# A change to a kernel

A Trainium2 kernel in Tile. Each change is traced through the code before it is run; then its result is given, and at the end why.

## The inputs

From the reference program:

~~~python
D_MODEL = 2048
BATCH = 1
SEQ = 256
DEPTH = 1
POOL_WINDOWS = (2, 4, 8, 16)
N_POOL_GROUPS = len(POOL_WINDOWS)
POOL_WIDTH = D_MODEL // 2
POOL_GROUP = POOL_WIDTH // N_POOL_GROUPS
HEAD_DIM = 128
ATTN_WIDTH = D_MODEL // 2
ATTN_HEADS = ATTN_WIDTH // HEAD_DIM
MOBA_BLOCK = 256
MOBA_TOPK = 3
Q_CHUNK = 64
IN_PROJ_WIDTH = POOL_WIDTH + 3 * ATTN_WIDTH + 2 * D_MODEL
N_GROUPS = 4
EXPERTS_PER_GROUP = 4
N_EXPERTS = N_GROUPS * EXPERTS_PER_GROUP
EXPERT_TOPK = 2
D_EXPERT = D_MODEL // 2
RMS_EPS = 1e-6
NEG_INF = -1e30
kernel_name = "hybrid_pool_moba_hmoe_block"
_drawn_inputs = setup_inputs
def setup_inputs(seed: int = 0) -> dict:
    key = jax.random.key(seed)
    ks = jax.random.split(key, 18)
    f32 = jnp.float32
    L = DEPTH
    def nrm(k, shape, scale):
        return jax.random.normal(k, shape, f32) * scale
    return {
        "x": nrm(ks[0], (BATCH, SEQ, D_MODEL), 1.0),
        "norm_mix": 1.0 + nrm(ks[1], (L, D_MODEL), 0.02),
        "w_in": nrm(ks[2], (L, D_MODEL, IN_PROJ_WIDTH), D_MODEL ** -0.5),
        "w_pool": nrm(ks[3], (L, N_POOL_GROUPS, POOL_GROUP, POOL_GROUP), POOL_GROUP ** -0.5),
        "pool_scale": 1.0 + nrm(ks[4], (L, POOL_WIDTH), 0.02),
        "w_branch_pool": nrm(ks[5], (L, POOL_WIDTH, D_MODEL), POOL_WIDTH ** -0.5),
        "w_branch_attn": nrm(ks[6], (L, ATTN_WIDTH, D_MODEL), ATTN_WIDTH ** -0.5),
        "w_out": nrm(ks[7], (L, D_MODEL, D_MODEL), D_MODEL ** -0.5),
        "norm_ffn": 1.0 + nrm(ks[8], (L, D_MODEL), 0.02),
        "w_r_group": nrm(ks[9], (L, D_MODEL, N_GROUPS), D_MODEL ** -0.5),
        "b_r_group": nrm(ks[10], (L, N_GROUPS), 0.01),
        "w_r_expert": nrm(ks[11], (L, N_GROUPS, D_MODEL, EXPERTS_PER_GROUP), D_MODEL ** -0.5),
        "b_r_expert": nrm(ks[12], (L, N_GROUPS, EXPERTS_PER_GROUP), 0.01),
        "w_gate": nrm(ks[13], (L, N_EXPERTS, D_MODEL, D_EXPERT), D_MODEL ** -0.5),
        "w_up": nrm(ks[14], (L, N_EXPERTS, D_MODEL, D_EXPERT), D_MODEL ** -0.5),
        "w_down": nrm(ks[15], (L, N_EXPERTS, D_EXPERT, D_MODEL), D_EXPERT ** -0.5),
        "norm_final": 1.0 + nrm(ks[16], (D_MODEL,), 0.02),
    }
def setup_inputs(seed=0):
    import zlib
    import numpy as np
    out = dict(_drawn_inputs(seed))
    spreads = {}
    factors = {'norm_mix': 4.903,
     'pool_scale': 2.81,
     'norm_ffn': 7.661,
     'b_r_group': 27.344,
     'b_r_expert': 22.725,
     'norm_final': 24.525}
    for name, (base, spread) in spreads.items():
        noise = np.random.default_rng([zlib.crc32(name.encode()), seed]).standard_normal(out[name].shape)
        drawn = base * np.exp(spread * noise) if base else spread * noise
        out[name] = __import__('jax').numpy.asarray(drawn.astype(out[name].dtype))
    for name, factor in factors.items():
        out[name] = (out[name] * factor).astype(out[name].dtype)
    return out
~~~

## The kernel

This version passes the check below.

~~~python
import math
from contextlib import ExitStack
import numpy as np
import concourse.bass as bass
import concourse.tile as tile
from concourse import mybir
from concourse._compat import with_exitstack
from concourse.bass import ds
F32 = mybir.dt.float32
F32R = mybir.dt.float32r
I32 = mybir.dt.int32
U32 = mybir.dt.uint32
BF16 = mybir.dt.bfloat16
AF = mybir.ActivationFunctionType
ALU = mybir.AluOpType
AX = mybir.AxisListType
PSUM = bass.MemoryType.PSUM
P = 128
D = 2048
S = 256
NT = S // P
KD = D // P
PW = 1024
HD = 128
NH = 8
NE = 16
NG = 4
DE = 1024
WINDOWS = (2, 4, 8, 16)
EPS = 1e-6
CAP = 64
NP = NE // 2
BIG = 1e30
KC = 4
CH = KC * 512
NRAW, NXW, NLW = 2, 5, 2
RW = 32
NBUSY = 40
NWARM = 18
@with_exitstack
def block_kernel(ctx, tc, A):
    nc = tc.nc
    out = A["out"]
    pe, act, dve, pool, sp = nc.tensor, nc.scalar, nc.vector, nc.gpsimd, nc.sync
    const = ctx.enter_context(tc.tile_pool(name="const", bufs=1))
    acc = const.tile([P, NT, D], F32, name="acc")
    ident = const.tile([P, P], F32, name="ident")
    tri = const.tile([P, 2, P], BF16, name="tri")
    iota = const.tile([P, CAP + 1], F32, name="iota")
    sel4 = const.tile([P, RW], F32, name="sel4")
    gmix = const.tile([P, KD], F32, name="gmix")
    gffn = const.tile([P, KD], F32, name="gffn")
    pscale = const.tile([P, 8], F32, name="pscale")
    br = const.tile([P, RW], F32, name="br")
    st = const.tile([P, 64], F32, name="st")
    halfc = const.tile([P, 2], F32, name="halfc")
    posm = const.tile([P, NT, NE], F32, name="posm")
    W = const.tile([P, NT, NE], F32, name="W")
    ovf = const.tile([P, 1], I32, name="ovf")
    gfin = const.tile([KD, P], F32, name="gfin")
    wraw = ctx.enter_context(tc.tile_pool(name="wraw", bufs=NRAW))
    ps = ctx.enter_context(tc.tile_pool(name="ps", bufs=2, space=PSUM))
    def pmm(shape=(P, 512), **k):
        return ps.tile(list(shape), F32, name="mm", bufs=4, **k)
    def ptp(shape=(P, 512)):
        return ps.tile(list(shape), F32, name="tp", bufs=2)
    def psc(shape=(P, 512)):
        return ps.tile(list(shape), F32, name="sc", bufs=2)
    act.dma_start(out=gmix, in_=A["norm_mix"])
    pool.memset(halfc, -0.5)
    def sum_eps(ssq, v):
        dve.tensor_reduce(v, ssq, AX.X, ALU.add)
        dve.tensor_scalar(v, v, 1.0 / D, EPS, ALU.mult, ALU.add)
    def rms(part, v0, rstd, k):
        v, y, z = (st[:, c + k:c + k + 1] for c in (40, 42, 44))
        pool.tensor_scalar(v, part, 1.0 / D, v0, ALU.mult, ALU.add)
        pool.tensor_tensor(y, v, halfc[:, 0:1], ALU.pow)
        pool.tensor_tensor(z, y, y, ALU.mult)
        pool.tensor_tensor(z, z, v, ALU.mult)
        pool.tensor_scalar(z, z, -0.5, 1.5, ALU.mult, ALU.add)
        pool.tensor_tensor(rstd, y, z, ALU.mult)
    d16 = [ctx.enter_context(tc.tile_pool(name=f"d16{i}", bufs=1, side="right")) for i in range(2)]
    dense = ctx.enter_context(ExitStack())
    dw, dn = (dense.enter_context(tc.tile_pool(name=n, bufs=2, side="right")) for n in ("dw", "dn"))
    astack = ExitStack()
    atp = astack.enter_context(tc.tile_pool(name="atp", bufs=2, side="right"))
    xstack = ExitStack()
    xp = xstack.enter_context(tc.tile_pool(name="xp", bufs=1))
    xp.tile([P, 24], F32, name="shift")
    xh = xp.tile([P, KD, S], F32R, name="xh")
    xl = xp.tile([P, KD, S], F32R, name="xl")
    dist = atp.tile([P, 384], F32, name="dist", bufs=1)
    warm = atp.tile([P, 256], BF16, name="warm", bufs=1)
    dve.memset(warm, 1.0)
    wps = psc((P, 256))
    for _ in range(NWARM):
        pe.matmul(wps, warm[:, 0:P], warm, start=True, stop=True)
    wr = dn.tile([P, KD, RW], F32, name="wr", bufs=1)
    def home(i, name, dtype, shape):
        return d16[i].tile(list(shape), dtype, name=name, tag="home", bufs=1)
    acts = [home(i, f"act{i}", F32, (P, 2, D)) for i in range(2)]
    def act8(i, a, b):
        return acts[i // 2][:, i % 2, 0:a * b].rearrange("p (a b) -> p a b", b=b)
    def t2(name, shape=(P, 512), dtype=F32):
        return dn.tile(list(shape), dtype, name=name, tag="t2", bufs=4)
    def split_raw(src, raw, parts, also=None):
        n = CH // parts
        for i in range(parts):
            c = slice(i * n, (i + 1) * n)
            sp.dma_start(out=raw[:, c], in_=src[:, c])
        res = []
        for h in range(2):
            wh = dw.tile([P, CH // 2], F32R, name="wh", bufs=2)
            wl = dw.tile([P, CH // 2], F32R, name="wl", bufs=2)
            m = min(n, CH // 2)
            for i in range(CH // 2 // m):
                c = slice(i * m, (i + 1) * m)
                o = slice(h * CH // 2 + i * m, h * CH // 2 + (i + 1) * m)
                act.copy(wh[:, c], raw[:, o])
                if also is not None:
                    also(2 * h + i)
                dve.tensor_tensor(wl[:, c], raw[:, o], wh[:, c].bitcast(F32), ALU.subtract)
            res.append((wh.rearrange("p (k n) -> p k n", n=512), wl.rearrange("p (k n) -> p k n", n=512)))
        return res
    def project(src, nchunk, stat, before=None, loaded=None, parts=1, after=None, also=None):
        res = [pmm() for _ in range(NT)]
        K = nchunk * KC
        for c in range(nchunk):
            if before is not None:
                before(c)
            if c % 2 == 0:
                raw = wraw.tile([P, 2 * CH], F32, name="raw")
            halves = split_raw(src[c], raw[:, c % 2 * CH:(c % 2 + 1) * CH], parts, also if c == 0 else None)
            if loaded is not None:
                loaded(c)
            def high(ki, t):
                k = c * KC + ki
                w = halves[ki // 2][0][:, ki % 2]
                pe.matmul(res[t], stat(0, k, t), w, start=(k == 0), stop=False)
                pe.matmul(res[t], stat(1, k, t), w, start=False, stop=False)
            def low(ki, t):
                k = c * KC + ki
                pe.matmul(res[t], stat(0, k, t), halves[ki // 2][1][:, ki % 2], start=False, stop=(k == K - 1))
            if after is not None and c == nchunk - 1:
                for t in range(NT):
                    for h in range(2):
                        for f in (high, low):
                            for ki in range(2):
                                f(2 * h + ki, t)
                    after(res, t)
            else:
                for h in range(2):
                    for f in (high, low):
                        for ki in range(2):
                            for t in range(NT):
                                f(2 * h + ki, t)
        return res
    rstd = st[:, 2:4]
    xt = [act8(1 + i, 8, S) for i in range(2)]
    def turned(k):
        return xt[k // 8][:, k % 8]
    def load_xt(c, eng, cuts):
        i = 0
        for j in cuts:
            eng.dma_start(out=xt[c // 2][:, 4 * c % 8 + i:4 * c % 8 + j], in_=A["x_t"][c, :, i:j])
            i = j
    def split_x(c, ks=range(4)):
        for k in (4 * c + i for i in ks):
            act.activation(xh[:, k], turned(k), AF.Copy, scale=gmix[:, k:k + 1])
            dve.scalar_tensor_tensor(xl[:, k], turned(k), gmix[:, k:k + 1], xh[:, k].bitcast(F32),
                                     op0=ALU.mult, op1=ALU.subtract)
    def x_first(c):
        if c == 0:
            load_xt(0, act, (1, 2, 4))
    def x_next(c):
        if c + 1 < 4:
            load_xt(c + 1, sp, (4,))
            split_x(c + 1)
    def rows(c):
        if c < NT:
            sp.dma_start(out=acc[:, c], in_=A["x"][c])
    def row_norm():
        for t in range(NT):
            for c in range(4):
                junk = t2("junk")
                act.activation(junk, acc[:, t, c * 512:(c + 1) * 512], AF.Square,
                               accum_out=st[:, 8 + 4 * t + c:9 + 4 * t + c])
            sum_eps(st[:, 8 + 4 * t:11 + 4 * t], st[:, 48 + t:49 + t])
            rms(st[:, 11 + 4 * t:12 + 4 * t], st[:, 48 + t:49 + t], rstd[:, t:t + 1], t)
    def xstat(part, k, t):
        return (xl if part else xh)[:, k, t * P:(t + 1) * P]
    win = A["w_in"]
    def in_block(nb, **kw):
        return project([win[nb, c] for c in range(4)], 4, xstat, **kw)
    band = act8(3, 4, 384)
    u = act8(0, NT, PW)
    r0 = in_block(0, before=x_first, loaded=x_next, parts=4, also=lambda i: split_x(0, (i,)))
    r1 = in_block(1, loaded=rows)
    row_norm()
    for b, r in enumerate((r0, r1)):
        for t in range(NT):
            act.activation(u[:, t, b * 512:(b + 1) * 512], r[t], AF.Copy, scale=rstd[:, t:t + 1])
    wpool = act8(1, 8, 256)
    def tables(c):
        if c == 0:
            sp.dma_start(out=ident, in_=A["c_ident"])
            sp.dma_start(out=pscale, in_=A["pool_scale"])
            sp.dma_start(out=wpool, in_=A["w_pool"].rearrange("p g k n -> p (g k) n"))
            sp.dma_start(out=band, in_=A["c_band"])
        if c == 2:
            sp.dma_start(out=dist, in_=A["c_dist"])
            sp.dma_start(out=iota, in_=A["c_iota"])
            trif = t2("trif", (P, 2, P))
            sp.dma_start(out=trif, in_=A["c_tri"])
            pool.tensor_copy(tri, trif)
            sp.dma_start(out=sel4, in_=A["c_sel"])
            sp.dma_start(out=gffn, in_=A["norm_ffn"])
            sp.dma_start(out=gfin, in_=A["norm_final"])
            sp.dma_start(out=wr, in_=A["w_r"])
            sp.dma_start(out=br, in_=A["b_r"].partition_broadcast(P))
    yph = xp.tile([P, 8, S], F32R, name="yph")
    ypl = xp.tile([P, 8, S], F32R, name="ypl")
    def pooled(g):
        mx = t2("mx", (P, 2, S))
        for j in range(2):
            c = 2 * g + j
            pm = psc((P, S))
            pe.matmul(pm, u[:, 0, c * P:(c + 1) * P], band[:, g, 0:256], start=True, stop=False)
            pe.matmul(pm[:, P:S], u[:, 1, c * P:(c + 1) * P], band[:, g, 256:384], start=False, stop=True)
            act.copy(mx[:, j], pm)
        for j in range(2):
            c = 2 * g + j
            pm = psc((P, S))
            for kk in range(2):
                pe.matmul(pm, wpool[:, 2 * g + kk, j * P:(j + 1) * P], mx[:, kk], start=(kk == 0), stop=(kk == 1))
            act.activation(yph[:, c], pm, AF.Copy, scale=pscale[:, c:c + 1])
            dve.scalar_tensor_tensor(ypl[:, c], pm, pscale[:, c:c + 1], yph[:, c].bitcast(F32),
                                     op0=ALU.mult, op1=ALU.subtract)
    kT = act8(2, NH, S)
    v = act8(3, NT, PW)
    for dst, b0 in ((kT, 4), (None, 2)):
        for b in range(2):
            r = in_block(b0 + b, loaded=tables if b0 + b == 4 else None)
            if b0 + b == 4:
                for g in range(4):
                    pooled(g)
            if b0 == 2 and b == 0:
                dst = qT = act8(1, NH, S)
            elif b0 == 2:
                dst = qT
            for t in range(NT):
                tmp = t2("qk")
                act.activation(tmp, r[t], AF.Copy, scale=rstd[:, t:t + 1])
                tp = ptp((P, 4, P))
                for h in range(4):
                    pe.transpose(tp[:, h], tmp[:, h * P:(h + 1) * P], ident)
                dve.tensor_copy(dst[:, 4 * b:4 * b + 4, t * P:(t + 1) * P], tp)
    for b in range(2):
        r = in_block(6 + b)
        for t in range(NT):
            act.activation(v[:, t, b * 512:(b + 1) * 512], r[t], AF.Copy, scale=rstd[:, t:t + 1])
    oh = xp.tile([P, NH, S], F32R, name="oh")
    ol = xp.tile([P, NH, S], F32R, name="ol")
    scale = HD ** -0.5
    for h in range(NH):
        slope = 2.0 ** (-8.0 * (h + 1) / NH)
        sc = psc((P, 384))
        pe.matmul(sc[:, 0:P], qT[:, h, 0:P], kT[:, h, 0:P], start=True, stop=True)
        pe.matmul(sc[:, P:384], qT[:, h, P:S], kT[:, h, :], start=True, stop=True)
        a = atp.tile([P, 384], F32, name="att", bufs=3)
        dve.scalar_tensor_tensor(a, dist, -slope / scale, sc, op0=ALU.mult, op1=ALU.add)
        sm = atp.tile([P, 8], F32, name="sm", bufs=4)
        dve.tensor_reduce(sm[:, 0:1], a[:, 0:P], AX.X, ALU.max)
        dve.tensor_reduce(sm[:, 1:2], a[:, P:384], AX.X, ALU.max)
        dve.tensor_scalar(sm[:, 2:4], sm[:, 0:2], -scale, None, ALU.mult)
        act.activation(a[:, 0:P], a[:, 0:P], AF.Exp, bias=sm[:, 2:3], scale=scale, accum_out=sm[:, 4:5])
        act.activation(a[:, P:384], a[:, P:384], AF.Exp, bias=sm[:, 3:4], scale=scale, accum_out=sm[:, 5:6])
        dve.reciprocal(sm[:, 6:8], sm[:, 4:6])
        dve.tensor_scalar(a[:, 0:P], a[:, 0:P], sm[:, 6:7], None, ALU.mult)
        dve.tensor_scalar(a[:, P:384], a[:, P:384], sm[:, 7:8], None, ALU.mult)
        tp = ptp((P, 384))
        pe.transpose(tp[:, 0:P], a[:, 0:P], ident)
        pe.transpose(tp[:, P:S], a[:, P:S], ident)
        pe.transpose(tp[:, S:384], a[:, S:384], ident)
        pt = atp.tile([P, 384], F32, name="pt", bufs=2)
        act.copy(pt, tp)
        po = psc((P, S))
        pe.matmul(po, v[:, 0, h * HD:(h + 1) * HD], pt[:, 0:S], start=True, stop=False)
        pe.matmul(po[:, P:S], v[:, 1, h * HD:(h + 1) * HD], pt[:, S:384], start=False, stop=True)
        act.copy(oh[:, h], po)
        dve.tensor_tensor(ol[:, h], po, oh[:, h].bitcast(F32), ALU.subtract)
    astack.close()
    pool.tensor_tensor(wr, wr, gffn.unsqueeze(2).to_broadcast([P, KD, RW]), ALU.mult)
    mT2 = [home(i, f"mT{i}", F32R, (P, 2, 2, KC, S)) for i in range(2)]
    mT = [mT2[j // 2][:, j % 2] for j in range(4)]
    for j in range(4):
        gates = []
        for b0 in (8, 12):
            r = in_block(b0 + j)
            gs = []
            for t in range(NT):
                g_ = t2("gate")
                act.activation(g_, r[t], AF.Sigmoid, scale=rstd[:, t:t + 1])
                gs.append(g_)
            gates.append(gs)
        for bi, (wb, (hi, lo)) in enumerate(((A["w_bp"], (yph, ypl)), (A["w_ba"], (oh, ol)))):
            r = project([wb[j, c] for c in range(2)], 2,
                        lambda part, k, t: (lo if part else hi)[:, k, t * P:(t + 1) * P])
            for t in range(NT):
                dve.tensor_tensor(gates[bi][t], gates[bi][t], r[t], ALU.mult)
        for t in range(NT):
            dve.tensor_tensor(gates[0][t], gates[0][t], gates[1][t], ALU.add)
        for c in range(2):
            tp = ptp((P, 2, S))
            for i in range(2):
                for t in range(NT):
                    pe.transpose(tp[:, i, t * P:(t + 1) * P],
                                 gates[0][t][:, (2 * c + i) * P:(2 * c + i + 1) * P], ident)
            hi, lo = (mT[j][:, p_, 2 * c:2 * c + 2] for p_ in range(2))
            act.copy(hi, tp)
            dve.tensor_tensor(lo, tp, hi.bitcast(F32), ALU.subtract)
    xstack.close()
    moe = ctx.enter_context(ExitStack())
    w2p = moe.enter_context(tc.tile_pool(name="w2p", bufs=NXW, reuse_waits="tile"))
    W3 = ["w30", "w31"]
    ring = ["w2"] * NXW + ["w30"] + ["raw"] * NRAW + ["w31"]
    pools = {"w2": w2p, "raw": wraw}
    names = iter(["w2"] * NXW + ["w4", "w30", "raw", "raw", "w31", "w5"] + ring * 40)
    def slot(names):
        nm = next(names)
        if nm in W3:
            return home(W3.index(nm), nm, F32, (P, 2, CH))
        return pools[nm].tile([P, 2, CH], F32, name=nm)
    def order(get):
        for fh in range(2):
            for m in ("w_gate", "w_up"):
                for c in range(4):
                    yield get(m, fh, c)
        for nb in range(4):
            for c in range(2):
                yield get("w_down", nb, c)
    class Stream:
        def __init__(self, srcs, names, halved=0):
            self.srcs, self.names, self.halved, self.ready, self.n = list(srcs), names, halved, [], 0
        def load(self, count, eng=sp):
            for _ in range(count):
                t_, src = slot(self.names), self.srcs[self.n]
                self.n += 1
                n = 1 if self.n <= len(self.srcs) - self.halved else 2
                for h in range(n):
                    c = slice(h * CH // n, (h + 1) * CH // n)
                    eng.dma_start(out=t_[:, :, c], in_=src[..., c])
                self.ready.append(t_.rearrange("p e (k n) -> p e k n", k=KC))
        def take(self):
            if not self.ready:
                self.load(1)
            return self.ready.pop(0)
    main = Stream((s_ for p_ in range(NP) for s_ in order(lambda m, i, c: A[m][p_, i, c])), names, halved=1)
    r2 = st[:, 4:6]
    rt = moe.enter_context(tc.tile_pool(name="rt", bufs=1))
    L = rt.tile([P, NT, RW], F32, name="L")
    gm = rt.tile([P, NT, 8], F32, name="gm")
    gi = rt.tile([P, NT, 8], U32, name="gi")
    em = rt.tile([P, NT, NE], F32, name="em")
    e8 = rt.tile([P, NT, 8], F32, name="e8")
    ei = rt.tile([P, NT, 8], U32, name="ei")
    fi = rt.tile([P, NT, 4], F32, name="fi")
    sel = rt.tile([P, NT, 4], F32, name="sel")
    ex = rt.tile([P, NT, 4], F32, name="ex")
    sm = rt.tile([P, 8, NT], F32, name="rsm")
    M = rt.tile([P, NT, NE], BF16, name="M")
    lgs = dn.tile([P, NT, P], F32, name="lgs", bufs=1)
    def residual(res, t, nb):
        a = acc[:, t, nb * 512:(nb + 1) * 512]
        dve.tensor_tensor(a, a, res[t], ALU.add)
        junk = t2("junk")
        act.activation(junk, a, AF.Square, accum_out=st[:, 8 + 4 * t + nb:9 + 4 * t + nb])
        if nb == 2:
            sum_eps(st[:, 8 + 4 * t:11 + 4 * t], st[:, 48 + t:49 + t])
        if nb == 3:
            rms(st[:, 11 + 4 * t:12 + 4 * t], st[:, 48 + t:49 + t], r2[:, t:t + 1], t)
    def turn(t, nb):
        a = acc[:, t, nb * 512:(nb + 1) * 512]
        tp = ptp((P, 4, P))
        x2 = t2("x2", (P, 4, P))
        for i in range(4):
            pe.transpose(tp[:, i], a[:, i * P:(i + 1) * P], ident)
        act.copy(x2[:, 0:2], tp[:, 0:2])
        (dve.tensor_copy if nb == 3 else act.copy)(x2[:, 2:4], tp[:, 2:4])
        lg = psc((P, P))
        for i in range(4):
            pe.matmul(lg[i * RW:(i + 1) * RW], wr[:, 4 * nb + i], x2[:, i], start=True, stop=True)
        if nb == 0:
            dve.tensor_copy(lgs[:, t], lg)
        else:
            dve.tensor_tensor(lgs[:, t], lgs[:, t], lg, ALU.add)
    def logits(t):
        lgp = ptp((P, RW))
        pe.matmul(lgp, lgs[:, t], sel4, start=True, stop=True)
        dve.scalar_tensor_tensor(L[:, t], lgp, r2[:, t:t + 1], br, op0=ALU.mult, op1=ALU.add)
    def route(t):
        dve.max(gm[:, t], L[:, t, 0:8])
        dve.max_index(gi[:, t], gm[:, t], L[:, t, 0:8])
        dve.tensor_copy(fi[:, t, 0:1], gi[:, t, 0:1])
        dve.tensor_scalar(sel[:, t], iota[:, 0:4], fi[:, t, 0:1], -BIG, ALU.not_equal, ALU.mult)
        dve.tensor_tensor(em[:, t].rearrange("p (g e) -> p g e", e=4),
                          L[:, t, 8:24].rearrange("p (g e) -> p g e", e=4),
                          sel[:, t].unsqueeze(2).to_broadcast([P, 4, 4]), ALU.add)
        dve.max(e8[:, t], em[:, t])
        dve.max_index(ei[:, t], e8[:, t], em[:, t])
        dve.tensor_copy(fi[:, t, 1:3], ei[:, t, 0:2])
        dve.tensor_scalar(M[:, t], iota[:, 0:NE], fi[:, t, 1:2], None, ALU.is_equal)
        dve.scalar_tensor_tensor(M[:, t], iota[:, 0:NE], fi[:, t, 2:3], M[:, t], op0=ALU.is_equal, op1=ALU.add)
    def place(t):
        pp = psc((P, 512))
        for i in range(t + 1):
            pe.matmul(pp[:, 0:NE], tri[:, 0 if i == t else 1], M[:, i], start=(i == 0), stop=(i == t))
        dve.tensor_tensor(posm[:, t], pp[:, 0:NE], M[:, t], ALU.mult)
    w4stack = ExitStack()
    pools["w4"] = w4stack.enter_context(tc.tile_pool(name="w4", bufs=1, reuse_waits="tile"))
    busy = rt.tile([P, 256], BF16, name="busy")
    spare = []
    sums = [[f() for _ in range(NT)] for f in (psc, ptp, pmm, pmm)]
    early = {2: 2, 4: 1, 6: 1, 8: 1, 10: 1, 12: 1}
    for n in range(16):
        j, nb = n // 4, n % 4
        if n % 2 == 0:
            raw = wraw.tile([P, 2 * CH], F32, name="raw")
        halves = split_raw(A["w_out"][nb, j], raw[:, n % 2 * CH:(n % 2 + 1) * CH], 1)
        if n % 2 == 1:
            main.load(early.get(n - 1, 0))
        def product(part, low, ki, t):
            pe.matmul(sums[nb][t], mT[j][:, part, ki, t * P:(t + 1) * P], halves[ki // 2][low][:, ki % 2],
                      start=(j == 0 and ki == 0 and not (part or low)), stop=(j == 3 and ki == 3 and low == 1))
        def products(h, t):
            for part, low in ((0, 0), (1, 0), (0, 1)):
                for ki in (2 * h, 2 * h + 1):
                    product(part, low, ki, t)
        if n < 15:
            for h in range(2):
                if n < 14:
                    for ki in (2 * h, 2 * h + 1):
                        for t in range(NT):
                            product(0, 0, ki, t)
                            product(1, 0, ki, t)
                    for ki in (2 * h, 2 * h + 1):
                        for t in range(NT):
                            product(0, 1, ki, t)
                else:
                    for t in range(NT):
                        products(h, t)
                        turn(t, h)
            if j == 3:
                for t in range(NT):
                    residual(sums[nb], t, nb)
        else:
            for t in range(NT):
                for h in range(2):
                    products(h, t)
                    if t == 0:
                        turn(h, 2)
                residual(sums[nb], t, nb)
                turn(t, nb)
                logits(t)
                if t == 0:
                    act.copy(busy, acc[:, 0, 3 * 512:3 * 512 + 256])
                    spare.append(sums[nb][0])
    for f in (route, place):
        for t in range(NT):
            f(t)
    dense.close()
    main.load(3)
    mp = moe.enter_context(tc.tile_pool(name="mp", bufs=2, side="right", reuse_waits="tile"))
    w5stack = ExitStack()
    pools["w5"] = w5stack.enter_context(tc.tile_pool(name="w5", bufs=1, side="right", reuse_waits="tile"))
    main.load(1)
    def combine():
        dve.tensor_scalar(sm[:, 0], gm[:, :, 0], -1.0, None, ALU.mult)
        dve.tensor_tensor(sm[:, 2], e8[:, :, 1], e8[:, :, 0], ALU.subtract)
        for t in range(NT):
            act.activation(ex[:, t], L[:, t, 0:4], AF.Exp, bias=sm[:, 0, t:t + 1], accum_out=sm[:, 1, t:t + 1])
        act.activation(sm[:, 3], sm[:, 2], AF.Exp)
        dve.scalar_tensor_tensor(sm[:, 4], sm[:, 3], 1.0, sm[:, 1], op0=ALU.add, op1=ALU.mult)
        dve.reciprocal(sm[:, 5], sm[:, 4])
        dve.tensor_tensor(sm[:, 6], sm[:, 5], sm[:, 3], ALU.mult)
        for t in range(NT):
            dve.tensor_scalar(W[:, t], iota[:, 0:NE], fi[:, t, 1:2], sm[:, 5, t:t + 1], ALU.is_equal, ALU.mult)
            dve.tensor_scalar(em[:, t], iota[:, 0:NE], fi[:, t, 2:3], sm[:, 6, t:t + 1], ALU.is_equal, ALU.mult)
        dve.tensor_tensor(W, W, em, ALU.add)
        cnt = ptp((P, 512))
        for t in range(NT):
            pe.matmul(cnt[:, 0:NE], tri[:, 1], M[:, t], start=(t == 0), stop=(t == NT - 1))
        dve.tensor_reduce(sm[:, 7, 0:1], cnt[:, 0:NE], AX.X, ALU.max)
        dve.tensor_copy(ovf, sm[:, 7, 0:1])
    mp2 = None
    h2 = []
    def keep():
        w5stack.close()
        p_ = moe.enter_context(tc.tile_pool(name="h2p", bufs=1, side="right", reuse_waits="tile"))
        for t in range(NT):
            h2.append(p_.tile([P, D], F32, name=f"h2{t}"))
            for c in range(2):
                act.activation(h2[t][:, c * 1024:(c + 1) * 1024], acc[:, t, c * 1024:(c + 1) * 1024], AF.Copy,
                               scale=r2[:, t:t + 1])
    def experts(stream, pcol, wcols, base, first=False, done=None, ends=None):
        nonlocal mp2
        G = mp.tile([P, NT, P], F32, name="G", bufs=1)
        for t in range(NT):
            pc = pcol(t)
            if base:
                pcb = mp.tile([P, 2], F32, name="pcb", bufs=2)
                dve.tensor_scalar(pcb, pc, -float(base), None, ALU.add)
                pc = pcb
            dve.tensor_tensor(G[:, t].rearrange("p (e s) -> p e s", e=2),
                              iota[:, 1:].unsqueeze(1).to_broadcast([P, 2, CAP]),
                              pc.unsqueeze(2).to_broadcast([P, 2, CAP]), ALU.is_equal)
        xg = mp.tile([P, KD, P], F32, name="xg", bufs=1)
        Gs = G
        if first:
            Gs = mp.tile([P, NT, P], F32, name="scat", bufs=1)
            for t in range(NT):
                dve.tensor_scalar(Gs[:, t], G[:, t], r2[:, t:t + 1], None, ALU.mult)
        def tokens(t, k):
            return acc[:, t, k * P:(k + 1) * P] if first else h2[t][:, k * P:(k + 1) * P]
        def gather(g):
            tp = ptp((P, 2, P))
            for t in range(NT):
                for i in range(2):
                    k = 2 * g + i
                    pe.matmul(tp[:, i], tokens(t, k), Gs[:, t], start=(t == 0 and i == 0),
                              stop=(t == NT - 1 and i == 1))
            dve.tensor_tensor(xg[:, 2 * g:2 * g + 2], tp,
                              gffn[:, 2 * g:2 * g + 2].unsqueeze(2).to_broadcast([P, 2, P]), ALU.mult)
        def mac(dst, lhs, k0, first, last, meanwhile=None):
            ws = stream.take()
            for ki in range(KC):
                if meanwhile is not None and ki % 2 == 0:
                    meanwhile((k0 + ki) // 2)
                for e in range(2):
                    pe.matmul(dst[e * CAP:(e + 1) * CAP], lhs[:, k0 + ki, e * CAP:(e + 1) * CAP], ws[:, e, ki],
                              start=(first and ki == 0), stop=(last and ki == KC - 1))
        def gather_next(g):
            for n in ((1,), (), (2, 3), (4,), (5,), (6,), (7,), ())[g]:
                gather(n)
        gather(0)
        for fh in range(2):
            pa, pu = pmm(), pmm()
            for dst in (pa, pu):
                for c in range(4):
                    mac(dst, xg, 4 * c, c == 0, c == 3, gather_next if fh == 0 and dst is pa else None)
                    if first and fh == 0 and dst is pa and c == 0:
                        for _ in range(NBUSY):
                            pe.matmul(spare[0][:, 0:256], tri[:, 0], busy, start=True, stop=True)
                if fh == 0 and dst is pa:
                    if first:
                        combine()
                    sct = ptp((P, 512))
                    for t in range(NT):
                        pe.transpose(sct[:, t * P:(t + 1) * P], G[:, t], ident)
                    sc = mp.tile([P, NT, P], F32R, name="scat", bufs=1)
                    act.copy(sc, sct[:, 0:S].rearrange("p (t n) -> p t n", t=NT))
                    wp_ = ptp((P, 512))
                    for t in range(NT):
                        pe.matmul(wp_[:, 0:2], G[:, t], wcols(t), start=(t == 0), stop=(t == NT - 1))
                    wsl = mp.tile([P, 1], F32, name="wsl")
                    act.copy(wsl[0:CAP], wp_[0:CAP, 0:1])
                    act.copy(wsl[CAP:P], wp_[CAP:P, 1:2])
                if fh == 1 and dst is pa and first:
                    keep()
            if mp2 is None:
                w4stack.close()
                mp2 = moe.enter_context(tc.tile_pool(name="mp2", bufs=1, reuse_waits="tile"))
            if fh == 0:
                hT = mp2.tile([P, 8, P], F32, name="hT")
            sg = mp2.tile([P, 512], F32, name="sg")
            act.activation(sg, pa, AF.Sigmoid)
            dve.tensor_tensor(sg, sg, pa, ALU.mult)
            dve.tensor_tensor(sg, sg, pu, ALU.mult)
            tp = ptp((P, 4, P))
            for i in range(4):
                pe.transpose(tp[:, i], sg[:, i * P:(i + 1) * P], ident)
            act.copy(hT[:, 4 * fh:4 * fh + 4], tp)
        for nb in range(4):
            if ends is not None and nb == 0:
                for t in range(NT):
                    ends.append(pmm())
                    pe.matmul(ends[t], ident, acc[:, t, 1536:], start=True, stop=False)
            py = pmm()
            end = ends is not None and nb == 3
            for c in range(2):
                mac(py, hT, 4 * c, c == 0, c == 1)
            if end:
                yh, yl = (mp2.tile([P, 512], F32R, name="y", bufs=2) for _ in range(2))
                act.activation(yh, py, AF.Copy, scale=wsl[:, 0:1])
                dve.scalar_tensor_tensor(yl, py, wsl[:, 0:1], yh.bitcast(F32), op0=ALU.mult, op1=ALU.subtract)
                for y in (yh, yl):
                    for t in range(NT):
                        pe.matmul(ends[t], sc[:, t], y, start=False, stop=(y is yl))
                for t in range(NT):
                    done(t, nb, ends[t])
                return
            y = mp2.tile([P, 512], F32, name="y", bufs=2)
            act.activation(y, py, AF.Copy, scale=wsl[:, 0:1])
            for t in range(NT):
                pt = psc()
                pe.matmul(pt, sc[:, t].bitcast(F32), y, start=True, stop=True)
                a = acc[:, t, nb * 512:(nb + 1) * 512]
                dve.tensor_tensor(a, a, pt, ALU.add)
                if done is not None:
                    done(t, nb, a)
    def pair(p_, **kw):
        experts(main, lambda t: posm[:, t, 2 * p_:2 * p_ + 2], lambda t: W[:, t, 2 * p_:2 * p_ + 2],
                0, p_ == 0, **kw)
    r3 = st[:, 6:8]
    part = [st[:, 20 + i:21 + i + 4 * (NT - 1):4] for i in range(4)]
    def broad(o):
        for nb in range(4):
            gb = ptp()
            for i in range(4):
                k = 4 * nb + i
                pe.matmul(gb[:, i * P:(i + 1) * P], ident[0:KD, k:k + 1].to_broadcast([KD, P]), gfin, start=True, stop=True)
            act.copy(o[:, 0, nb * 512:(nb + 1) * 512], gb)
    def block(o, nb, sums):
        c = slice(nb * 512, (nb + 1) * 512)
        for t in range(NT):
            junk = mp2.tile([P, 512], F32, name="sg")
            act.activation(junk, sums[t], AF.Square, accum_out=st[:, 20 + 4 * t + nb:21 + 4 * t + nb])
        for t in (1, 0):
            dve.tensor_tensor(o[:, t, c], sums[t], o[:, 0, c], ALU.mult)
        if nb == 2:
            dve.tensor_tensor(st[:, 50:52], part[0], part[1], ALU.add)
            dve.tensor_tensor(st[:, 50:52], st[:, 50:52], part[2], ALU.add)
            dve.tensor_scalar(st[:, 50:52], st[:, 50:52], 1.0 / D, EPS, ALU.mult, ALU.add)
    def finish(o):
        v, y, z = (st[:, c:c + 2] for c in (40, 42, 44))
        dve.scalar_tensor_tensor(v, part[3], 1.0 / D, st[:, 50:52], op0=ALU.mult, op1=ALU.add)
        pool.tensor_tensor(y, v, halfc, ALU.pow)
        dve.tensor_tensor(z, y, y, ALU.mult)
        dve.scalar_tensor_tensor(z, z, -0.5, v, op0=ALU.mult, op1=ALU.mult)
        dve.scalar_tensor_tensor(r3, z, 1.5, y, op0=ALU.add, op1=ALU.mult)
        for t in range(NT):
            for c0, c1 in ((0, 512), (512, 1024), (1024, 2048)) if t == 0 else ((0, 1024), (1024, 2048)):
                a = o[:, t, c0:c1]
                if t == 1 and c0 == 0:
                    act.activation(a, a, AF.Copy, scale=r3[:, t:t + 1])
                else:
                    dve.tensor_scalar(a, a, r3[:, t:t + 1], None, ALU.mult)
                sp.dma_start(out=out[t, :, c0:c1], in_=a)
    for p_ in range(NP - 1):
        pair(p_)
    ends, sums = [], []
    o = slot(names)
    broad(o)
    def done(t, nb, a):
        sums.append(a)
        if t == NT - 1:
            block(o, nb, sums[-NT:])
    pair(NP - 1, done=done, ends=ends)
    finish(o)
    for t in range(NT):
        act.copy(acc[:, t, 1536:], ends[t])
    nmax = nc.values_load(ovf[0:1, 0:1], min_val=0, max_val=S)
    with tc.If(nmax > CAP):
        with tc.For_i(0, NP, 1) as i:
            pc2 = mp.tile([P, NT, 2], F32, name="pc2", bufs=1)
            wc2 = mp.tile([P, NT, 2], F32, name="wc2", bufs=1)
            for t in range(NT):
                dve.tensor_copy(pc2[:, t], posm[:, t, ds(i * 2, 2)])
                dve.tensor_copy(wc2[:, t], W[:, t, ds(i * 2, 2)])
            for base in range(CAP, S, CAP):
                srcs = order(lambda m, a, c: A[m][ds(i, 1), a, c])
                experts(Stream(srcs, iter(W3 * 12)), lambda t: pc2[:, t], lambda t: wc2[:, t], base)
        o = slot(iter(W3))
        broad(o)
        for nb in range(4):
            block(o, nb, [acc[:, t, nb * 512:(nb + 1) * 512] for t in range(NT)])
        finish(o)
    moe.close()
def _constants():
    c = {}
    c["c_ident"] = np.eye(P, dtype=np.float32)
    tri = np.zeros((P, 2, P), np.float32)
    tri[:, 0] = np.triu(np.ones((P, P), np.float32))
    tri[:, 1] = 1.0
    c["c_tri"] = tri
    c["c_iota"] = np.tile(np.arange(CAP + 1, dtype=np.float32), (P, 1))
    c["c_sel"] = np.tile(np.eye(RW, dtype=np.float32), (P // RW, 1))
    t = np.arange(S)
    d = (t[:, None] - t[None, :]).astype(np.float32)
    d[d < 0] = BIG
    c["c_dist"] = np.concatenate([d[:P, :P], d[P:, :]], axis=1)
    band = np.zeros((P, 4, 384), np.float32)
    for g, w in enumerate(WINDOWS):
        m = np.zeros((S, S), np.float32)
        for q in range(S):
            lo = max(0, q - w + 1)
            m[lo:q + 1, q] = np.float32(1.0) / np.float32(min(q + 1, w))
            m[q, q] -= np.float32(1.0)
        band[:, g, 0:256] = m[:P, :]
        band[:, g, 256:384] = m[P:, P:]
    c["c_band"] = band
    return c
def _layout(i):
    a = {k: np.asarray(v) for k, v in i.items()}
    o = {}
    def blocks(w, k, n):
        return np.ascontiguousarray(w.reshape(k // KC, KC, P, n, 512).transpose(3, 0, 2, 1, 4)).reshape(n, k // KC, P, CH)
    def eblocks(w, k, n):
        e = w.shape[0]
        return np.ascontiguousarray(w.reshape(e // 2, 2, k // KC, KC, P, n, 512).transpose(0, 5, 2, 4, 1, 3, 6)).reshape(
            e // 2, n, k // KC, P, 2, CH)
    o["x"] = a["x"].reshape(NT, P, D)
    o["x_t"] = np.ascontiguousarray(o["x"].reshape(S, 4, 4, P).transpose(1, 3, 2, 0))
    o["w_in"] = blocks(a["w_in"][0], KD, 16)
    o["w_bp"] = blocks(a["w_branch_pool"][0], 8, 4)
    o["w_ba"] = blocks(a["w_branch_attn"][0], 8, 4)
    o["w_out"] = blocks(a["w_out"][0], KD, 4)
    o["w_gate"] = eblocks(a["w_gate"][0], KD, 2)
    o["w_up"] = eblocks(a["w_up"][0], KD, 2)
    o["w_down"] = eblocks(a["w_down"][0], 8, 4)
    o["w_pool"] = np.ascontiguousarray(a["w_pool"][0].reshape(4, 2, P, 256).transpose(2, 0, 1, 3))
    for n, src in (("norm_mix", "norm_mix"), ("norm_ffn", "norm_ffn"), ("pool_scale", "pool_scale")):
        o[n] = np.ascontiguousarray(a[src][0].reshape(-1, P).T)
    wr = np.zeros((D, RW), np.float32)
    wr[:, 0:4] = a["w_r_group"][0]
    wr[:, 8:24] = a["w_r_expert"][0].transpose(1, 0, 2).reshape(D, NE)
    o["w_r"] = np.ascontiguousarray(wr.reshape(KD, P, RW).transpose(1, 0, 2))
    br = np.zeros(RW, np.float32)
    br[0:4] = a["b_r_group"][0]
    br[4:8] = -3e38
    br[8:24] = a["b_r_expert"][0].reshape(NE)
    o["b_r"] = br
    o["norm_final"] = a["norm_final"].reshape(KD, P)
    o.update(_constants())
    return {k: np.ascontiguousarray(v) for k, v in o.items()}
def kernel(**inputs):
    import concourse.bacc as bacc
    from concourse.bass_utils import run_bass_kernel_spmd
    arrays = _layout(inputs)
    nc = bacc.Bacc("TRN2", target_bir_lowering=False, num_devices=1)
    aps, feed = {}, {}
    for name, a in arrays.items():
        feed[f"in_{name}"] = a
        aps[name] = nc.dram_tensor(f"in_{name}", a.shape, mybir.dt.from_np(a.dtype), kind="ExternalInput").ap()
    aps["out"] = nc.dram_tensor("out_0", (NT, P, D), F32, kind="ExternalOutput").ap()
    with tile.TileContext(nc) as tc:
        block_kernel(tc, aps)
    r = run_bass_kernel_spmd(nc, [feed], core_ids=[0])
    return r.results[0]["out_0"].reshape(1, S, D)
~~~

## The check

Each version is built for the chip and then run in the instruction-level simulator with its race detector on. The run must end, and the outputs must be finite and agree with the reference within bounds. A version can fail by a data race, a semaphore race, a deadlock, NaN or inf, wrong values, a read of memory that it has not written, or a refusal by the build. The simulator fills memory that was never written with NaN and refuses most reads of bytes that still belong to an earlier tile. Tile gives a tile its slot at its first write; tiles of one tag take their slots in the order in which the code first writes them, while other ready work may be reordered; a deadlock over slots is found when the kernel is built.

## Change 1, to the kernel above

~~~diff
--- before.py
+++ after.py
@@ -33,7 +33,7 @@
 BIG = 1e30
 KC = 4
 CH = KC * 512
-NRAW, NXW, NLW = 2, 5, 2
+NRAW, NXW, NLW = 2, 6, 2
 RW = 32
 NBUSY = 40
 NWARM = 18
@@ -421,7 +421,7 @@
     busy = rt.tile([P, 256], BF16, name="busy")
     spare = []
     sums = [[f() for _ in range(NT)] for f in (psc, ptp, pmm, pmm)]
-    early = {2: 2, 4: 1, 6: 1, 8: 1, 10: 1, 12: 1}
+    early = {2: 3, 4: 1, 6: 1, 8: 1, 10: 1, 12: 1}
     for n in range(16):
         j, nb = n // 4, n % 4
         if n % 2 == 0:
@@ -737,7 +737,7 @@
     import concourse.bacc as bacc
     from concourse.bass_utils import run_bass_kernel_spmd
     arrays = _layout(inputs)
-    nc = bacc.Bacc("TRN2", target_bir_lowering=False, num_devices=1)
+    nc = bacc.Bacc("TRN2", target_bir_lowering=False, num_devices=1, dynamic_dma_scratch_size=512)
     aps, feed = {}, {}
     for name, a in arrays.items():
         feed[f"in_{name}"] = a
~~~

### Trace

1. Hunks in order.
 - `NXW` goes 5 to 6. Pool `w2p` gets six slots of [P, 2, CH] F32. `ring` and `names` also use `NXW`, so both sequences change.
 - `early[2]` goes 2 to 3: one more `main.load` at n = 3, on the sp queue.
 - `dynamic_dma_scratch_size=512` changes the DMA scratch reserve of SBUF.

2. Does the sixth slot fit? One slot is 2·2048·4 = 16384 bytes per partition. The Trainium skill's SBUF page gives 224 KiB active with 16 KiB normally held for descriptor scratch. With 512 held, 229376 − 512 = 228864 remain.
 - Const, padded to 32 bytes: acc 16384, ident 512, tri 512, iota 288, sel4 128, gmix 64, gffn 64, pscale 32, br 128, st 256, halfc 32, posm 128, W 128, ovf 32, gfin 512 = 19200.
 - `wraw` 32768, two `d16` pools 32768, `dw` 4·4096 = 16384, `dn` 2048 + 8192 + 1024 = 11264.
 - `w2p` 98304, `w4` 16384, `rt` 256+64+64+128+64+64+32+32+32+64+64+512 = 1376.
 - The `w_out` phase sums to 228448, which leaves a few hundred bytes.

3. Later phases: `mp` (G 1024, xg 8192, scat 1024, small tiles 192 = 10432) and `w5` 16384 replace `dense` (27648), a total 832 bytes smaller. `h2p` is 16384 and replaces `w5`; `mp2` is 10240 and replaces `w4`. Space closes.

4. Does the small scratch starve a DMA? Every `dma_start` is issued from `sp` or `act`. The skill's DMA page places descriptor rings in the carveout only for GpSimd-issued DMAs, and `pool` issues none here. No printed line needs the 16 KiB.

5. Early loads. `main.load(early.get(n - 1, 0))` runs at odd n: 3 at n=3, then one each at n=5, 7, 9, 11, 13, eight in all. Names 0..5 are `w2`, 6 is `w4` (n=11), 7 is `w30` (n=13). `w30` takes the `home` slot of `d16[0]` from `mT2[0]`, whose last readers are the j=1 products at n=7. That order closes. Then `main.load(3)` takes raw, raw, w31 after the loop, when `mT2[1]` is finished, and `main.load(1)` takes `w5`. Twelve tiles are ready, matching the twelve leading names.

6. The steady ring. From name 12 the period is 10: positions 0..5 `w2`, 6 `w30`, 7 and 8 `raw`, 9 `w31`. Each pair takes 16 + 8 = 24 chunks. First trip: takes 0..11 come from ready tiles, and take 12 calls `load(1)` with name 12, a `w2` whose predecessor (name 0) was already consumed. Middle trip: name 18 is `w30`, its predecessor name 7, also consumed. These close.

7. Is anything other than the stream drawn from `names`? `o = slot(names)` is, between `for p_ in range(NP - 1)` and `pair(NP - 1, ...)`. Seven pairs consume 168 chunks, so `o` receives name 168. In the old sequence (168 − 11) mod 9 = 4, a `w2`, one slot of five, leaving four for the stream. Now (168 − 12) mod 10 = 6, which is `w30`.

8. What does `w30` mean for `o`? `slot` returns `home(0, "w30", ...)`, built with `tag="home", bufs=1`: one slot. `broad(o)` writes `o[:, 0, ...]` by `act.copy(o[:, 0, nb * 512:(nb + 1) * 512], gb)` before the last pair, so `o` owns the slot from there. Its later accesses are in `block(o, nb, ...)`, called by `done`, and in `finish(o)`, which scales it and sends it out.

9. Does the last pair need that slot? Its 24 loads take names 169..192. Name 178 gives (178 − 12) mod 10 = 6, another `w30`; name 188 does too. Name 178 carries source 177, item 9 of the pair's order: `w_up`, fh=0, c=1. Its first write, the sp DMA, needs the slot of `o` released. That needs `finish(o)`, which needs `r3`, the sums and `block` for nb=3, all following the pair's down products. Those need `hT`, computed from `pu`, whose matmul waits for name 178. The cycle closes, and the single-slot tag has no second slot.

10. Can reordering escape? Tiles of one tag are first written in code order, so `o` precedes name 178 on this tag. The fallback `If` path uses `iter(W3 * 12)` and its own `slot(iter(W3))` after its loop, so it has no such hold, but it comes later.

11. Ranking: the space total fits, narrowly, and nothing else changed produces a fault. The `home` slot cycle is independent of data and present on every schedule. The forecast is a deadlock over slots, found when the kernel is built.

Verdict before the run: it deadlocks (chance of passing: 3 in 100).

### Result

The version deadlocked.

~~~text
DeadlockException: Deadlock detected!
Tile w30_7014 (needed by I-7015, InstDMACopy from kernel.py::352) is waiting for a slot of tag 'home' of pool 'd160' (bufs=1); all of that tag's slots are held by w30_6821.
Tile mm_7098 (needed by I-7101, InstMatmult from kernel.py::540) is waiting for a slot of tag 'mm' (without tag= or offset=, a tile's tag is its name) of pool 'ps' (bufs=4); all of that tag's slots are held by mm_7002, mm_7003, mm_7094, mm_7096.
Tile raw_7169 (needed by I-7170, InstDMACopy from kernel.py::352) is waiting for a slot of tag 'raw' (without tag= or offset=, a tile's tag is its name) of pool 'wraw' (bufs=2); all of that tag's slots are held by raw_7024, raw_7034.
If the tiles on a line above must be live at the same time, raise bufs= for their tag or give some of them another tag.
  line 746, in kernel: with tile.TileContext(nc) as tc:
~~~

## Trying a fix

Steps 7 to 9 found this: w30_6821 is the tile of `o = slot(names)`, and w30_7014 is the stream's name 178, waiting on tag 'home' of 'd160' (bufs=1). The mm and raw lines are queued behind it. `o` needs a slot of the six-deep `w2` tag.

~~~diff
--- before.py
+++ after.py
@@ -650,5 +650,5 @@
         pair(p_)
     ends, sums = [], []
-    o = slot(names)
+    o = slot(iter(["w2"]))
     broad(o)
     def done(t, nb, a):
~~~

`o` now holds one of six `w2` slots, leaving five to rotate, and both `home` slots stay with the stream. The last pair takes names 168 to 191, whose predecessors on each tag are consumed earlier. `o` waits only for name 162, a down chunk of the previous pair. No tile or pool grows, so the spare bytes remain. The main risk is a fault in scratch that the deadlock hid. Chance of passing: 88 in 100.

The patched version passed the check.

The run confirms that the deadlock is gone and that no space or scratch fault lay behind it; the patched version was not run on a chip. The patch cures the fault and keeps the six `w2` slots, the extra early load and the scratch size. It gives up one `w2` slot of the stream while `o` lives. Changing the order of `ring` so that name 168 is a `w2` could also serve.

## Why change 1 failed

The rule comes from the code and the message: a one-slot tag cannot serve two tiles that must be live together. With `NXW` = 5, the draw gave `o` one of five `w2` slots, so the stream could go on through the other four. Nothing in `o = slot(names)` asked for that; it followed from the sequence of `names` and the 168 draws made before it.

On a chip. The build stops while the instructions are being ordered, so no program exists and nothing reaches a chip.

The trace in hindsight. The forecast before the run was right, by the right cause: steps 7 to 9 decided it, with the arithmetic of name 168 and the single-slot tag.

Step 9 is false in "item 9 of the pair's order: `w_up`, fh=0, c=1". Counted from 0, items 0 to 3 are `w_gate` fh=0, 4 to 7 `w_up` fh=0, and item 9 is `w_gate`, fh=1, c=1. Its "computed from `pu`, whose matmul waits for name 178" is therefore false too: the waiting matmul writes `pa` of fh=1. The cycle stands, because the down products need the second half of `hT`.

The space total of 228448 bytes recounts correctly. The patched version keeps the six slots and the scratch size and passes, which settles the doubts of steps 2 to 4 for the check.

To carry over. When a change alters the sequence of a shared iterator of slot names, or the number of draws before a long-lived tile, recompute which name each long-lived tile drawn from it receives, and whether the slots that its tag has left are enough for the later draws that must be filled before that tile is released. A one-slot tag has none left.
